# A change to a kernel

A Trainium2 kernel in raw Bass for eight cores. Each change is traced through the code before it is run; then its result is given, and at the end why.

## The inputs

From the reference program:

~~~python
D_MODEL = 1024
BATCH = 4
SEQ = 4096
DEPTH = 1
D_MIX = 2 * D_MODEL
D_POOL = D_MIX // 2
D_MLSTM = D_MIX - D_POOL
POOL_WINDOWS = (2, 4, 8, 16)
N_POOL_GROUPS = len(POOL_WINDOWS)
POOL_GROUP_DIM = D_POOL // N_POOL_GROUPS
N_HEADS = 4
HEAD_DIM = D_MLSTM // N_HEADS
QKV_BLOCK = 4
N_QKV_BLOCKS = D_MLSTM // QKV_BLOCK
CONV_WIDTH = 5
CHUNK = 128
N_DIRS = 2
EPS = 1e-6
NEG_INF = -1e30
def setup_inputs(seed: int = 0) -> dict:
    key = jax.random.key(seed)
    ks = jax.random.split(key, 20)
    nrm = jax.random.normal
    f32 = jnp.float32
    x = nrm(ks[0], (BATCH, SEQ, D_MODEL), f32)
    norm_in_g = 1.0 + 0.1 * nrm(ks[1], (DEPTH, D_MODEL), f32)
    w_in = nrm(ks[2], (DEPTH, D_MODEL, 2 * D_MIX), f32) * D_MODEL ** -0.5
    pool_w = nrm(ks[3], (DEPTH, N_POOL_GROUPS, POOL_GROUP_DIM, POOL_GROUP_DIM), f32) * POOL_GROUP_DIM ** -0.5
    pool_scale = 1.0 + 0.1 * nrm(ks[4], (DEPTH, D_POOL), f32)
    conv_w = nrm(ks[5], (DEPTH, CONV_WIDTH, D_MLSTM), f32) * CONV_WIDTH ** -0.5
    conv_b = 0.01 * nrm(ks[6], (DEPTH, D_MLSTM), f32)
    w_q = nrm(ks[7], (DEPTH, N_QKV_BLOCKS, QKV_BLOCK, QKV_BLOCK), f32) * QKV_BLOCK ** -0.5
    w_k = nrm(ks[8], (DEPTH, N_QKV_BLOCKS, QKV_BLOCK, QKV_BLOCK), f32) * QKV_BLOCK ** -0.5
    w_v = nrm(ks[9], (DEPTH, N_QKV_BLOCKS, QKV_BLOCK, QKV_BLOCK), f32) * QKV_BLOCK ** -0.5
    w_gates = nrm(ks[10], (DEPTH, N_DIRS, 3 * D_MLSTM, 2 * N_HEADS), f32) * (3 * D_MLSTM) ** -0.5
    b_i = 0.1 * nrm(ks[11], (DEPTH, N_DIRS, N_HEADS), f32)
    b_f = jnp.linspace(3.0, 6.0, N_HEADS, dtype=f32) + 0.1 * nrm(ks[12], (DEPTH, N_DIRS, N_HEADS), f32)
    b_gates = jnp.concatenate([b_i, b_f], axis=-1)
    mh_norm_w = 1.0 + 0.1 * nrm(ks[13], (DEPTH, D_MLSTM), f32)
    skip_w = 1.0 + 0.1 * nrm(ks[14], (DEPTH, D_MLSTM), f32)
    w_out = nrm(ks[15], (DEPTH, D_MIX, D_MODEL), f32) * D_MIX ** -0.5
    norm_out_g = 1.0 + 0.1 * nrm(ks[16], (D_MODEL,), f32)
    return {"x": x, "norm_in_g": norm_in_g, "w_in": w_in, "pool_w": pool_w, "pool_scale": pool_scale,
            "conv_w": conv_w, "conv_b": conv_b, "w_q": w_q, "w_k": w_k, "w_v": w_v,
            "w_gates": w_gates, "b_gates": b_gates, "mh_norm_w": mh_norm_w, "skip_w": skip_w,
            "w_out": w_out, "norm_out_g": norm_out_g}
~~~

## The kernel

This version passes the check below. Parts that the changes do not touch are left out, as marked.

~~~python
import numpy as np
import concourse.bass as bass
import concourse.mybir as mybir
from concourse.bass_utils import run_bass_kernel_spmd
F32 = mybir.dt.float32
BF16 = mybir.dt.bfloat16
AF = mybir.ActivationFunctionType
ALU = mybir.AluOpType
D = 1024
SEQ = 4096
NOWN = 2048
EPS = 1e-6
POOL_WINDOWS = (2, 4, 8, 16)
BAND_AT = [0, 130, 262, 398]
BAND_END_AT = [542, 671, 801, 933]
N_BAND = 1072
N_TPE = 9
def merged(*lists):
    placed = []
    for n, elements in enumerate(lists):
        total = sum(w for w, _ in elements) or 1.0
        at = 0.0
        for j, (w, steps) in enumerate(elements):
            placed.append((at / total, n, j, steps))
            at += w
    placed.sort(key=lambda p: p[:3])
    return [s for p in placed for s in p[3]]
def x_list(tiles):
    out = []
    for x in tiles:
        turn = [("xT", x), ("uTd" if x % 2 else "uTa", x)] if x < N_TPE else [("xtr", x)]
        out.append((1.0, ([("xstat", 5)] if x == 5 else []) + [("xn", x)] + ([("xstat", x + 2)] if x < 3 else []) + ([("xdma", x + 3)] if 5 <= x + 3 < 32 else [])))
        ahead = [("xstat", x + 1)] if 5 <= x < 31 else []
        out.append((1.0, turn + ahead + ([("utst", x // 4)] if x % 4 == 3 and x >= 15 else [])))
    return out
def pace(name, i):
    if name == "px":
        return ("mx", 1 + i // 4, 1 + 2 * (i % 4))
    if name == "pz":
        return ("mx", 3 + i // 4, 1 + 2 * (i % 4))
    if name == "mz":
        return ("conv", 7, i)
    if i < 4:
        return ("mx", 7, 2 * i)
    return ("U", 0, 28 + (i - 4) // 4, i % 4)
WO_ROWS = (12, 13, 14, 15, 9, 10, 11, 0, 1, 2, 3)
def paced(steps, names):
    behind = {}
    for name, n in names:
        for i in range(n):
            behind.setdefault(pace(name, i), []).append(("wld", name, i))
    return [s for st in steps for s in [st] + behind.get(st, [])]
# ... lines 53 to 71 left out
def kv_list(T):
    turn = [(0.5, [("cT", T), ("cTa" if T % 2 else "cTd", T)])]
    return turn + [(0.5, [("vt", T, 0)]), (0.5, [("vt", T, 1), ("va1", T)] + ([("vrst", T)] if T >= 16 else []))]
def scan_list(d, T, kv=()):
    upd = T != (31 if d == 0 else 16)
    out = [(0.6, [("S", 0, T), ("srst", T)])] + list(kv) if d == 0 else []
    def u(h):
        return [("U", d, T, h), ("X", d, T, h)] if upd else []
    def cb(h):
        return [("cb", d, T, h)] if upd else []
    def ev(j):
        return [("hf", T, j)] if d == 0 else [("ho", T, 2 * j), ("ho", T, 2 * j + 1)]
# ... lines 84 to 95 left out
        for T in range(4 * b, 4 * b + 4):
# ... lines 97 to 103 left out
    for T in range(4 * b, 4 * b + 4):
        out += scan_list(0, T, kv_list(T + 1) if T % 4 != 3 else ())
    return out
def px_elements(T):
    return [(1.75, [("px", T, 0)]), (1.75, [("px", T, 1)])]
def bulk_list(p):
    first, second = px_elements(2 * p + 1), px_elements(2 * p) if p >= 8 else []
    if p == 15:
        return first + second + [(1.75, [("mz", p, j)] + ([("wld", "wo2")] if j == 3 else [])) for j in range(4)]
    out = first + [(1.75, [("pz", p + 1, 0)]), (1.75, [("pz", p + 1, 1)])]
    out += [(0.35, [("band", p + 1, 0)]), (1.75, [("pz", p + 1, 2)]), (0.35, [("band", p + 1, 1)]), (1.75, [("pz", p + 1, 3)])]
    if p == 7:
        return out + [(0.35, [("band", 8, 2)]), (0.35, [("band", 8, 3)])]
    out += [(0.0, [("ldu", p - 1)]), (0.35, [("band", p + 1, 2)]), second[0], (0.35, [("band", p + 1, 3)]), second[1]]
    return out + [(1.75, [("mz", p, j)]) for j in range(4)]
LENGTH = {"mx": 1.73, "conv": 1.08, "q": 0.25, "gate": 1.6, "gc": 0.7, "vt": 0.22, "cT": 0.45, "S": 0.45, "B": 0.67, "U": 0.25,
# ... lines 120 to 142 left out
    def spread(start, length, elements):
        total, at, out = sum(w for w, _ in elements), 0.0, []
        for w, steps in elements:
            out.append((start + length * at / total, steps))
            at += w
        return out
# ... lines 149 to 154 left out
        for T in range(4 * b, 4 * b + 4):
# ... lines 156 to 164 left out
    def ready(st):
        if st[0] == "U":
            return max(pd, state.get(("vt", st[2]), 0.0))
        if st[0] == "B":
            return max(bb, state.get((0, st[2] - 1, 2 * st[3] + 1), 0.0), state.get(("vt", st[2]), 0.0), state.get(("S", st[2]), 0.0))
        if st[0] == "gc":
            return state.get(("gate", st[1]), 0.0)
        if st[0] == "vt":
            return state.get(("gc", st[1] // 4), 0.0)
        return 0.0
    def first(steps):
        return next((st for st in steps if st[0] in LENGTH), None)
    def allowed(steps):
        return all(n in placed for st in steps for n in needs(st))
# ... lines 179 to 181 left out
        queue = (scan, fill, gates, tiles)[n]
        if n in (0, 2) and first(queue[0][1]) and ready(first(queue[0][1])) > now:
            n = next((m for at, m in heads if m == 1 and at < heads[0][0] + 0.12 or m == 0 and n == 2 and not ready(first(scan[0][1]) or ("none",)) > now), n)
        steps = (scan, fill, gates, tiles)[n].pop(0)[1]
# ... lines 186 to 202 left out
def fa_list(T):
    return [(2.5, [("bn", T)]), (2.0, [("rs", T)]), (0.5, [("nm", T)]), (2.5, [("hn", T)]), (2.8, [("sct", T)]),
            (1.5, [("hT", T), ("ymt", T)]), (5.0, [("ym", T)])]
def fb_list(T):
    return [(3.5, [("wo", T, 0), ("oo", T, 0)]), (4.5, [("wo", T, 1), ("oo", T, 1)]), (1.5, [("osq", T)]), (1.0, [("os", T)]),
            (1.0, [("outt", T), ("outst", T)])]
def last_tiles(bulk):
    pieces = [s for _, e in bulk for s in e]
    assert sorted(pieces) == sorted([("px", 15, i) for i in range(2)] + [(n, 8, j) for n in ("pz", "band") for j in range(4)]), pieces
    placed = [(0.0, [("ldx", 17), ("ldh", 16), ("ldct", 16)])]
    for T, at in ((17, (0.1, 1.2, 2.8, 4.6, 5.8, 7.2, 8.4)), (16, (9.2, 10.0, 10.3, 11.8, 12.6, 13.0, 14.0))):
        placed += [(t, e) for t, (_, e) in zip(at, scan_list(1, T))]
    for T, at in ((18, (0.0, 0.2, 2.6, 2.7, 3.0, 6.3, 8.6)), (17, (9.0, 10.9, 13.4, 13.5, 14.0, 16.0, 18.2)),
                  (16, (14.6, 16.8, 18.4, 18.5, 19.0, 21.5, 24.5))):
        placed += [(t, e) for t, (_, e) in zip(at, fa_list(T))]
    for T, at in ((19, (2.0, 7.0, 10.5, 12.2, 14.0)), (18, (19.5, 23.0, 27.0, 27.2, 29.0)), (17, (26.8, 30.4, 34.2, 34.4, 36.5))):
        placed += [(t, e) for t, (_, e) in zip(at, fb_list(T))]
    placed += [(14.1, [("ldx", 16)])]
    placed += [(t, [("px", 15, i)]) for i, t in enumerate((0.3, 5.0))]
    placed += [(t, [("pz", 8, j)]) for j, t in enumerate((10.3, 12.0, 14.2, 16.5))]
    placed += [(t, [("band", 8, j)]) for j, t in enumerate((13.6, 16.0, 18.3, 18.8))]
    placed += [(34.0, [("wo", 16, 0), ("oo", 16, 0)]), (37.0, [("osqh", 0), ("osh",)]), (37.5, [("wo", 16, 1), ("oo", 16, 1), ("osqh", 1), ("os", 16)])]
    placed += [(40.0, [("outth", 0), ("outsth", 0), ("outth", 1), ("outsth", 1)])]
    return [s for _, e in sorted(placed, key=lambda p: p[0]) for s in e]
def fold_lists(b):
    if b == 0:
        return [(1.0, [])] + [(0.3, [("bdt", i)]) for i in range(24, 32)]
    if b == 1:
        return [(1.5, [("aq", h), ("aqev", h)]) for h in range(2)] + [(0.5, [("ldpw",)])]
    if b == 2:
        return [(1.0, [("pws", g)]) for g in range(4)]
    if b == 3:
        return [(1.0, [("pfold", i)]) for i in range(16)]
    return []
def order():
    folds = [[("bdt", 8 * n + cc) for n in range(3)] for cc in range(8)]
    steps = [("xdma", x) for x in range(5)] + [("gdiag",), ("cd", 0), ("cd", 1), ("xstat", 0), ("grow", 0), ("grow", 1)]
    steps += [s for f in folds[:5] for s in f] + [("xstat", 1), ("fold", 0), ("fold", 1)]
    for x in range(5):
        steps += [s for _, e in x_list([x]) for s in e]
        steps += {0: [("wld", "mx", 1)], 2: [("wld", "mx", 2), ("wld", "mx", 3)]}.get(x, [])
        if x == 0:
            steps += [s for f in folds[5:] for s in f]
        if x < 3:
            steps += [("fold", 2 * x + 2), ("fold", 2 * x + 3)]
    steps += [("foldev",)]
    for b in range(5):
        tiles = x_list([x for x in range(4 * b + 5, 4 * b + 9) if x < 32])
        tiles = [(6.0, [])] + tiles + [(0.5, [])] if b == 0 else tiles + [(1.5, [])]
        steps += merged(a_list(b), b_list(b - 1) if b > 0 else [], tiles, fold_lists(b))
    bulk = []
    for p in range(13, 6, -1):
        bulk += bulk_list(p)
    steps += scan_blocks()
    share = sum(w for w, _ in bulk) / 14
    steps = paced(steps, (("px", 8), ("pz", 8), ("mz", 8), ("out", len(WO_ROWS))))
    steps += [("ldx", 30), ("ldx", 29)]
    for T in range(31, 16, -1):
        steps += [("ldc", T - 1), ("ldqv", T - 1)]
        if T == 17:
            return steps + last_tiles(bulk)
        if T == 30:
            steps += [("ldx", 31)]
        if 16 <= T <= 28:
            steps += [("ldx", T)]
        if T == 30:
            steps += [("ldh", 29)]
        if 17 <= T <= 29:
            steps += [("ldh", T - 1)]
        if T >= 17:
            steps += [("ldct", T - 1)]
        part, w = [], 0.0
        if T >= 30:
            part = bulk_list(14)[8:14] if T == 31 else bulk_list(14)[14:]
        while T < 30 and bulk and (w + bulk[0][0] / 2 <= share * 1.001 or T == 16):
            part.append(bulk.pop(0))
            w += part[-1][0]
        steps += merged(scan_list(1, T) + ([(6.0, [])] if T <= 17 else []), fa_list(T + 1) if T < 31 else [], fb_list(T + 2) if 16 < T < 30 else [], part)
def mm_drain(st):
    kind = st[0]
    return {"grow": ("act", "grow"), "cT": ("act", "cTa") if kind == "cT" and st[1] % 2 else ("dve", "cTd"), "xT": ("dve", "uTd") if kind == "xT" and st[1] % 2 else ("act", "uTa"), "mx": ("act", "mx"),
            "conv": ("act", "conv"), "q": ("dve", "q"), "gate": ("dve", "gb1"), "gc": ("act", "gx"), "vt": ("act", "vt"), "S": ("dve", "SR"), "px": ("act", "px"),
            "pz": ("act", "pz"), "mz": ("act", "mz"), "band": ("dve", "band"), "hT": ("dve", "ymt"), "wo": ("dve", "oo"),
            "aq": ("dve", "aqev"), "pfold": ("act", "pfold")}.get(kind)
class Plan:
    def __init__(self, steps):
        self.steps = steps
        self.nth, self.total = {}, {}
        self.use, self.freed = {}, {"mm": [], "pd": [], "bb": []}
        for st in steps:
            self.total[st[0]] = self.total.get(st[0], 0) + 1
            assert st not in self.nth, st
            self.nth[st] = self.total[st[0]]
            if st[0] == "S":
                self.nth[("SR",) + st[1:]] = self.nth[st]
            kind = st[0]
            if kind == "fold" and st[1] == 0:
                self.take("pd", ("fold",), "dve", ("foldev",))
            elif mm_drain(st):
                engine, drain = mm_drain(st)
                self.take("mm", st, engine, (drain,) + st[1:])
            elif kind == "UU":
                self.take("pd" if st[2] % 2 == 0 else "bb", st, "dve", ("X1",) + st[1:])
            elif kind == "U":
                self.take("pd", st, "dve", ("X",) + st[1:])
            elif kind == "B" and st[1] == 0:
                self.take("bb", st, "dve", ("hf",) + st[2:])
            elif kind == "B":
                self.take("bb", st, "dve", ("ho", st[2], 2 * st[3] + 1))
    def take(self, ring, st, engine, drain):
        self.use[st] = len(self.freed[ring])
        self.freed[ring].append((engine, drain))
class Lane:
    def __init__(self, name, eng, sems, plan):
        self.name, self.eng, self.sems, self.plan = name, eng, sems, plan
        self.seen = {}
    def wait_ge(self, sem, n):
        if n > self.seen.get(sem, 0):
            self.eng.wait_ge(self.sems[sem], n)
            self.seen[sem] = n
    def after(self, engine, *step):
        self.wait_ge(engine + "_" + step[0], self.plan.nth[step])
class Sems(dict):
    def __init__(self, nc):
        super().__init__()
        self.nc = nc
    def __missing__(self, name):
        self[name] = self.nc.alloc_semaphore(name="s_" + name)
        return self[name]
class K:
    pass
def bank_free(pe, ring, depth, st):
    u = pe.plan.use[st]
    if u >= depth:
        engine, drain = pe.plan.freed[ring][u - depth]
        pe.after(engine, *drain)
def mm(lane, k, *st):
    return k.MM[lane.plan.use[st] % 4]
def build_program():
    nc = bass.Bass("TRN2", target_bir_lowering=False)
    k = K()
    def din(name, shape, dt=F32):
        return nc.dram_tensor(name, shape, dt, kind="ExternalInput").ap()
# ... lines 346 to 358 left out
    k.out = nc.dram_tensor("out", [NOWN, D], F32, kind="ExternalOutput").ap()
    def dscr(name, shape, dt):
        return nc.dram_tensor(name, shape, dt, kind="Internal").ap()
# ... lines 362 to 369 left out
    def area(size):
        o = at[0]
        at[0] += (size + 31) // 32 * 32
        return o
    def sb(name, shape, dt, offset):
        return nc.alloc_sbuf_tensor_at("sb_" + name, shape, dt, offset=offset)
    def fresh(name, shape, dt):
        n = 1
        for s in shape[1:]:
            n *= s
        return sb(name, shape, dt, area(n * (4 if dt == F32 else 2)))
# ... lines 381 to 407 left out
    k.CS = [fresh(f"cs{h}", [128, 2, 257], F32) for h in range(4)]
    k.ST = [fresh(f"st{i}", [128, 4, 128], BF16) for i in range(2)]
    k.SR = fresh("sr", [128, 4, 128], BF16)
    k.JUNK = fresh("junk", [128, D], BF16)
    o_cb, o_hf = area(4 * 2 * 1056), area(12352)
    k.CB = [[sb(f"cb{i}_{h}", [128, 2, 257], BF16, o_cb + (i * 4 + h) * 1056) for h in range(4)] for i in range(2)]
    k.HF = [sb(f"hf{i}", [128, D], F32, o_hf + i * 4096) for i in range(2)]
    k.VAR = [sb(f"var{i}", [128, 4, 257], BF16, o_hf + 8192 + i * 2080) for i in range(2)]
    k.HF3 = [k.HF[1], k.HF[0], sb("hf3_2", [128, D], F32, o_hf + 8192)]
    k.BDT = sb("bdt", [128, 24, 128], F32, o_cb)
# ... lines 418 to 433 left out
    k.HN = sb("hn", [128, D], BF16, o + 14336)
    k.CT3 = [sb("ct3_0", [128, D], BF16, o + 16384)]
    o = area(33280)
    k.UT = [sb(f"ut{i}", [128, 8, 528], BF16, o + i * 8448) for i in range(2)]
# ... lines 438 to 450 left out
    k.SMZ = [sb(f"smz{i}", [128, 8, 256], BF16, o + i * 4096) for i in range(2)]
    k.CT3.append(sb("ct3_1", [128, D], BF16, o_gin + 2048))
    k.C3 = [sb(f"c3_{i}", [128, 8, 128], BF16, o + 8192 + i * 2048) for i in range(3)]
    o = area(16384)
    k.QTB = [sb(f"qtb{i}", [128, 4, 8, 128], BF16, o + i * 8192) for i in range(2)]
    k.Q3 = [sb(f"q3_{i}", [128, 8, 128], BF16, o + 8192 + i * 2048) for i in range(2)]
    k.YM = [sb(f"ym{i}", [128, 8, 128], BF16, o + 12288 + i * 2048) for i in range(2)]
    k.WPXT = sb("w_pxt", [128, 8, D], BF16, o)
    o_yp = o
    o = area(8192)
    k.XT += [sb(f"xt{i}", [128, D], F32, o + (i - 3) * 4096) for i in (3, 4)]
    k.CT = [sb(f"ct{i}", [128, D], BF16, o + i * 2048) for i in range(4)]
    k.OO = [sb(f"oo{i}", [128, D], F32, o + i * 4096) for i in range(2)] + [sb("oo2", [128, D], F32, o_oo2)]
    o = area(8320)
    k.VAF = [sb(f"vaf{i}", [128, 4, 257], BF16, o + i * 2080) for i in range(4)]
    k.VA3 = [sb(f"va3_{i}", [128, 4, 257], BF16, o + 4096 + i * 2080) for i in range(2)]
    k.YPT = [sb(f"ypt{i}", [128, 8, 256], BF16, o_yp + i * 4096) for i in range(2)] + [sb("ypt2", [128, 8, 256], BF16, o)]
    k.MM = [nc.alloc_psum_tensor(f"ps_mm{i}", [128, 512], F32) for i in range(4)]
    k.BB = nc.alloc_psum_tensor("ps_bb", [128, 2, 512], F32)
    k.PD = nc.alloc_psum_tensor("ps_pd", [128, 2, 512], F32)
# ... lines 471 to 474 left out
    sp_program(Lane("sp", nc.sync, sems, plan), k)
# ... lines 476 to 482 left out
def nth_of(T, ring):
    return len([t for t in range(16, T + 1) if t % ring == T % ring])
def sp_program(sp, k):
# ... lines 486 to 488 left out
    for kind, *a in sp.plan.steps:
# ... lines 490 to 524 left out
        elif kind == "qst":
            b = a[0]
            sp.after("dve", "q", b, 7)
            e.dma_start(out=k.Q_s[b - 4, :, :].rearrange("p (t c q) -> p t c q", c=8, q=128),
                        in_=k.QTB[b % 2][:, :, :, :]).then_inc(s[f"qst{b % 2}"], 16)
        elif kind == "srst":
            T = a[0]
            sp.after("dve", "SR", 0, T)
            e.dma_start(out=k.SR_s[T - 16, :, :].rearrange("p (h t) -> p h t", t=128), in_=k.SR[:, :, :]).then_inc(s["srst"], 16)
        elif kind == "vrst":
            T = a[0]
            sp.wait_ge("pool_vr", T - 15)
            e.dma_start(out=k.VAR_s[T - 16, :, :].rearrange("p (h e) -> p h e", e=257),
                        in_=k.VAR[T % 2][:, :, :]).then_inc(s[f"vrst{T % 2}"], 16)
        elif kind == "hfst":
            T = a[0]
# ... lines 541 to 547 left out
        elif kind == "ldu":
            p = a[0]
            if p >= 13:
                sp.after("pe", "conv", 6, 7)
                sp.after("pe", "gate", 6)
                sp.after("pe", "vt", 27, 1)
                sp.after("pool", "halo", 7)
            if p <= 12:
                sp.after("pe", "pz", p + 2, 3)
                sp.after("pe", "mz", p + 2, 3)
            if p == 7:
                sp.wait_ge("utst1", 16)
                e.dma_start(out=k.UTP[1][:, :, 128:256], in_=k.UT15_s[:, :, :]).then_inc(s["ldu1"], 16)
            else:
                b = p // 2
                sp.wait_ge(f"utst{b % 2}", {4: 32, 5: 48, 6: 64, 7: 80}[b])
                e.dma_start(out=k.UTP[p % 2][:, :, :], in_=k.UT_s[b - 4, :, p % 2, :, :]).then_inc(s[f"ldu{p % 2}"], 16)
        elif kind == "ldc":
            T = a[0]
            b, i = T // 4, T % 4
            if T >= 28:
                sp.after("pe", "S", 0, 31)
                sp.after("pe", "gate", 7)
                sp.wait_ge("cst1", 32)
            if T <= 28:
                sp.after("pool", "ym", T + 3)
            sp.wait_ge(f"cst{b % 2}", 16 * ((b - 4) // 2 + 1))
            e.dma_start(out=k.C3[T % 3][:, :, :], in_=k.C_s[b - 4, :, i * 1024:(i + 1) * 1024].rearrange("p (c q) -> p c q", q=128)).then_inc(s[f"ldc{T % 3}"], 16)
        elif kind == "ldqv":
            T = a[0]
            b, i = T // 4, T % 4
            sp.after("pe", "B", 0, 31, 1)
            sp.wait_ge("qst1", 32)
            if T <= 29:
                sp.after("pe", "B", 1, T + 2, 1)
            sp.wait_ge(f"qst{b % 2}", 16 * ((b - 4) // 2 + 1))
            e.dma_start(out=k.Q3[T % 2][:, :, :], in_=k.Q_s[b - 4, :, i * 1024:(i + 1) * 1024].rearrange("p (c q) -> p c q", q=128)).then_inc(s[f"ldqv{T % 2}"], 16)
            sp.after("pe", "U", 0, 30, 3)
            if T <= 29:
                sp.after("pe", "U", 1, T + 2, 3)
            sp.wait_ge(f"vrst{T % 2}", 16 * nth_of(T, 2))
            e.dma_start(out=k.VA3[T % 2][:, :, :], in_=k.VAR_s[T - 16, :, :].rearrange("p (h e) -> p h e", e=257)).then_inc(s[f"ldqv{T % 2}"], 16)
            sp.wait_ge("srst", 16 * (T - 15))
            e.dma_start(out=k.ST[T % 2][:, :, :], in_=k.SR_s[T - 16, :, :].rearrange("p (h t) -> p h t", t=128)).then_inc(s[f"ldqv{T % 2}"], 16)
        elif kind == "ldct":
            T = a[0]
            sp.after("pe", "vt", 31, 1)
            sp.after("dve", "xn", 31)
            if T <= 29:
                sp.after("pe", "U", 1, T + 2, 3)
            sp.wait_ge(f"ldc{T % 3}", 16 * (ldx_nth(T) - (1 if T % 3 == 1 else 0)))
            e.dma_start_transpose(out=k.CT3[T % 2][:].rearrange("p (c q) -> p c q", q=128),
                                  in_=k.C3[T % 3][:, :, :].rearrange("p c q -> p (c q)")).then_inc(s[f"ldqv{T % 2}"], 16)
        elif kind == "ldh":
            T = a[0]
            if T == 29:
                sp.wait_ge("vrst0", 128)
                sp.wait_ge("vrst1", 128)
                sp.after("pe", "B", 1, 31, 1)
                sp.after("pe", "U", 1, 31, 3)
            else:
                sp.after("act", "hn", T + 3)
                sp.after("dve", "bn", T + 3)
            sp.wait_ge(f"hfst{T % 2}", 16 * nth_of(T, 2))
            e.dma_start(out=k.HF3[(31 - T) % 3][:], in_=k.HF_s[T - 16, :, :]).then_inc(s[f"ldh{(31 - T) % 3}"], 16)
        elif kind == "ldx":
            T = a[0]
            if T == 31:
                sp.after("pe", "U", 1, 31, 3)
            elif T == 30:
                sp.after("pe", "U", 0, 30, 3)
            elif T == 29:
                sp.after("pe", "vt", 31, 1)
                sp.after("pe", "gate", 7)
                sp.after("pe", "conv", 7, 7)
            else:
                sp.wait_ge(f"outst{T % 3}", 16 * ldx_nth(T + 3))
            e.dma_start(out=k.OO[T % 3][:], in_=k.xl[T * 128:(T + 1) * 128, :]).then_inc(s[f"ldx{T % 3}"], 16)
        elif kind == "outsth":
            half = a[0]
            cols = slice(half * 512, (half + 1) * 512)
            sp.after("dve", "outth", half)
            e.dma_start(out=k.out[0:128, cols], in_=k.OO[1][:, cols]).then_inc(s["outst1"], 16)
        elif kind == "outst":
            T = a[0]
            sp.after("dve", "outt", T)
            e.dma_start(out=k.out[(T - 16) * 128:(T - 15) * 128, :], in_=k.OO[T % 3][:]).then_inc(s[f"outst{T % 3}"], 16)
def ct_free(lane, T):
    if T < 4:
        lane.after("dve", "xn", 4)
    elif T < 20:
        lane.after("pe", "UU", T // 4 - 1 if T < 16 else 3, 3)
    else:
        lane.after("pe", "U", 0, T - 4, 3)
def c_of(lane, k, T):
    if T == 31:
        lane.after("act", "conv", 7, 7)
        return k.CTB[1][:, 3, :, :]
    lane.wait_ge(f"ldc{T % 3}", 16 * (ldx_nth(T) - (1 if T % 3 == 1 else 0)))
    return k.C3[T % 3]
def qv_of(lane, k, T):
    if T == 31:
        lane.after("dve", "q", 7, 7)
        lane.wait_ge("pool_vr", 16)
        lane.after("dve", "SR", 0, 31)
        lane.after("act", "cTa", 31)
        return k.QTB[1][:, 3, :, :], k.VAR[1], k.CT[3], k.SR
    lane.wait_ge(f"ldqv{T % 2}", 64 * ((31 - T) // 2 + (1 - T % 2)))
    return k.Q3[T % 2], k.VA3[T % 2], k.CT3[T % 2], k.ST[T % 2]
def ldx_nth(T):
    return len([t for t in range(T, 32) if t % 3 == T % 3])
def xt_of(x):
    return x if x in (3, 4) else x % 3
def xt_nth(x):
    return len([t for t in range(x + 1) if xt_of(t) == xt_of(x)])
def wait_turned(lane, x):
    if x < N_TPE:
        lane.after(*(("dve", "uTd", x) if x % 2 else ("act", "uTa", x)))
    else:
        lane.wait_ge(f"tr{x % 2}", 16 * sum(2 if t % 4 == 0 else 1 for t in range(N_TPE + (x - N_TPE) % 2, x + 1, 2)))
def wait_u(lane, x):
    wait_turned(lane, x)
    if x >= 1:
        wait_turned(lane, x - 1)
def pool_program(pool, k):
    s, e = pool.sems, pool.eng
    w_in_v = k.w_in.rearrange("(kc p) c -> p kc c", p=128)
    w_out_v = k.w_out.rearrange("(k p) d -> p k d", p=128)
    load_w_mx(pool, k, w_in_v, 0)
    e.memset(k.ONE[:], 1.0).then_inc(s["pool_one"], 1)
    e.memset(k.MH[:], -0.5).then_inc(s["pool_mh"], 1)
    e.memset(k.SUF[:, 3, :], 0.0).then_inc(s["pool_suf3"], 1)
    pool.wait_ge("pool_mh", 1)
    for kind, *a in pool.plan.steps:
        if kind == "xstat":
            x = a[0]
            c = (x % 4) * 4
            pool.after("act", "xstat", x)
            if x >= 4:
                pool.after("dve", "xn", x - 4)
            e.tensor_scalar_add(out=k.SSR[:, c + 1:c + 2], in0=k.SSR[:, c:c + 1], scalar1=EPS).then_inc(s["pool_xms"], 1)
            pool.wait_ge("pool_xms", x + 1)
            e.tensor_tensor(out=k.SSR[:, c + 2:c + 3], in0=k.SSR[:, c + 1:c + 2], in1=k.MH[:, 0:1],
                            op=ALU.pow).then_inc(s["pool_xstat"], 1)
        elif kind == "cd":
            j = a[0]
            pool.wait_ge("dve_idb", 1)
            pool.wait_ge("c_sm", 16)
            e.tensor_tensor(out=k.CD[:, j * 5:(j + 1) * 5, :], in0=k.IDB[:, :].unsqueeze(1).broadcast_to([128, 5, 128]),
                            in1=k.CW[:, j * 5:(j + 1) * 5].unsqueeze(2).broadcast_to([128, 5, 128]), op=ALU.mult).then_inc(s["pool_cd"], 1)
        elif kind == "edge":
            if a[0] == 0:
                e.memset(k.MXT[0][:, :, 0:2], 0.0).then_inc(s["pool_edge"], 1)
            else:
                pool.after("pe", "conv", 5, 7)
                pool.after("pe", "gate", 5)
                pool.after("pe", "vt", 23, 1)
                e.memset(k.MXT[1][:, :, 514:516], 0.0).then_inc(s["pool_edge"], 1)
        elif kind == "halo":
            b = a[0]
            pool.after("act", "mx", b - 1, 7)
# ... lines 709 to 724 left out
        elif kind == "va1":
            T = a[0]
# ... lines 727 to 733 left out
                                op=ALU.mult).then_inc(s["pool_va"], 1)
            else:
                ga = k.GA[:, T - 16, :].unsqueeze(2)
                e.tensor_copy(out=k.VAF[i][:, :, 256:257], in_=ga[:, 0:4, :])
                e.tensor_tensor(out=k.VAF[i][:, :, 0:256], in0=k.VAR[T % 2][:, :, 0:256], in1=ga[:, 0:4, :].broadcast_to([128, 4, 256]),
                                op=ALU.mult).then_inc(s["pool_va"], 1)
                e.tensor_copy(out=k.VAR[T % 2][:, :, 256:257], in_=ga[:, 4:8, :])
                pool.wait_ge("pool_va", T + 1)
                e.tensor_tensor(out=k.VAR[T % 2][:, :, 0:256], in0=k.VAR[T % 2][:, :, 0:256], in1=ga[:, 4:8, :].broadcast_to([128, 4, 256]),
                                op=ALU.mult).then_inc(s["pool_vr"], 1)
        elif kind == "wld":
            if a[0] == "mx":
                pool.wait_ge("xt2" if a[1] == 1 else "xt4", 16)
                load_w_mx(pool, k, w_in_v, a[1])
            elif a[0] == "wo2":
                pool.wait_ge("utst1", 80)
                pool.after("pe", "pz", 15, 3)
                pool.after("pe", "mz", 15, 3)
                e.dma_start(out=k.WO[:, 4:9, :], in_=w_out_v[:, 4:9, :], max_dma_last_dim=4096).then_inc(s["c_wo"], 16)
            else:
                name, i = a
                pool.after("pe", *pace(name, i))
                if name == "px":
                    e.dma_start(out=k.WPXT[:, i, :], in_=k.w_pxT[i * 128:(i + 1) * 128, :], max_dma_last_dim=4096).then_inc(s["c_wpxt"], 16)
                elif name == "pz":
                    if i == 0:
                        e.dma_start(out=k.BND[:], in_=k.bands[:, :], max_dma_last_dim=4096).then_inc(s["c_bnd"], 16)
                    e.dma_start(out=k.WPZ[:, i, :], in_=w_in_v[:, i, D:2 * D], max_dma_last_dim=4096).then_inc(s["c_wpz"], 16)
                elif name == "mz":
                    pool.after("pe", "mx", 7, 7)
                    e.dma_start(out=k.WMZ[:, i, :], in_=w_in_v[:, i, 3 * D:4 * D], max_dma_last_dim=4096).then_inc(s["c_wmz"], 16)
                else:
                    row = WO_ROWS[i]
                    wait_u(pool, 31)
                    pool.after("dve", "xn", 31)
                    if row < 4:
                        pool.wait_ge("utst0", 64)
                    e.dma_start(out=k.WO[:, row, :], in_=w_out_v[:, row, :], max_dma_last_dim=4096).then_inc(s["c_wo"], 16)
        elif kind == "rs":
            T = a[0]
            pool.after("dve", "bn", T)
            if T < 31:
                pool.after("act", "hn", T + 1)
            n = 31 - T
            e.tensor_scalar_add(out=k.RS[:, 0:4], in0=k.MV[:, :, 1], scalar1=EPS).then_inc(s["pool_rs1"], 1)
            pool.wait_ge("pool_rs1", n + 1)
            e.tensor_tensor(out=k.RS[:, 4:8], in0=k.RS[:, 0:4], in1=k.MH[:, 0:4], op=ALU.pow).then_inc(s["pool_rs"], 1)
        elif kind == "sct":
            T = a[0]
            c = c_of(pool, k, T)
            if T == 31:
                pool.wait_ge("cst1", 32)
            else:
                pool.wait_ge(f"ldqv{T % 2}", 64 * ((31 - T) // 2 + (1 - T % 2)))
            e.tensor_tensor(out=c[:, :, :], in0=c[:, :, :], in1=k.SKIP.unsqueeze(2).broadcast_to([128, 8, 128]),
                            op=ALU.mult).then_inc(s["pool_sct"], 1)
        elif kind == "ym":
            T = a[0]
            p, t = T // 2, (T % 2) * 128
            pool.after("pool", "sct", T)
            pool.after("dve", "ymt", T)
            e.tensor_tensor(out=k.TT[:, :, :], in0=k.TT[:, :, :], in1=c_of(pool, k, T)[:, :, :], op=ALU.add).then_inc(s["pool_tadd"], 1)
            pool.wait_ge("pool_tadd", 32 - T)
            pool.after("act", "mz", p, 3)
            if T <= 29:
                pool.after("pe", "wo", T + 2, 1)
            else:
                pool.after("pe", "B", 0, 31, 1)
                pool.wait_ge("qst1", 32)
            e.tensor_tensor(out=k.YM[T % 2][:, :, :], in0=k.TT[:, :, :], in1=k.SMZ[p % 2][:, :, t:t + 128], op=ALU.mult).then_inc(s["pool_ym"], 1)
        elif kind == "osh":
            pool.after("act", "osqh", 0)
            e.tensor_scalar(out=k.SS[:, 6:7], in0=k.SS[:, 4:5], scalar1=1.0 / D, scalar2=EPS,
                            op0=ALU.mult, op1=ALU.add).then_inc(s["pool_osh"], 1)
        elif kind == "os" and a[0] == 16:
            pool.after("act", "osqh", 1)
            pool.after("dve", "outt", 17)
            e.tensor_scalar(out=k.SS[:, 7:8], in0=k.SS[:, 5:6], scalar1=1.0 / D, scalar2=None, op0=ALU.mult).then_inc(s["pool_os1"], 1)
            pool.after("pool", "osh")
            pool.wait_ge("pool_os1", 16)
            e.tensor_tensor(out=k.SS[:, 1:2], in0=k.SS[:, 6:7], in1=k.SS[:, 7:8], op=ALU.add).then_inc(s["pool_os1"], 1)
            pool.wait_ge("pool_os1", 17)
            e.tensor_tensor(out=k.SS[:, 2:3], in0=k.SS[:, 1:2], in1=k.MH[:, 0:1], op=ALU.pow).then_inc(s["pool_os"], 1)
        elif kind == "os":
            T = a[0]
            n = 31 - T
            pool.after("act", "osq", T)
            if T < 31:
                pool.after("dve", "outt", T + 1)
            e.tensor_scalar(out=k.SS[:, 1:2], in0=k.SS[:, 0:1], scalar1=1.0 / D, scalar2=EPS,
                            op0=ALU.mult, op1=ALU.add).then_inc(s["pool_os1"], 1)
            pool.wait_ge("pool_os1", n + 1)
            e.tensor_tensor(out=k.SS[:, 2:3], in0=k.SS[:, 1:2], in1=k.MH[:, 0:1], op=ALU.pow).then_inc(s["pool_os"], 1)
def load_w_mx(pool, k, w_in_v, j):
    pool.eng.dma_start(out=k.WMX[:, :, j * 256:(j + 1) * 256], in_=w_in_v[:, :, 2 * D + j * 256:2 * D + (j + 1) * 256],
                       max_dma_last_dim=4096).then_inc(pool.sems[f"c_wmx{j}"], 16)
def vaf_free(lane, T):
    if 4 <= T < 20:
        lane.after("pe", "UU", T // 4 - 1 if T < 16 else 3, 3)
    elif T >= 20:
        lane.after("pe", "B", 0, T - 4, 1)
        lane.after("pe", "U", 0, T - 4, 3)
def var_free(lane, T):
    if T >= 18:
        lane.wait_ge(f"vrst{T % 2}", 16 * nth_of(T - 2, 2))
    else:
        lane.after("pe", "gc", 3)
        lane.after("pe", "pfold", 15)
def act_program(act, k):
    s, e = act.sems, act.eng
    for kind, *a in act.plan.steps:
# ... lines 845 to 863 left out
        elif kind == "cTa":
            T = a[0]
            act.after("pe", "cT", T)
            ct_free(act, T)
            e.activation(out=k.CT[T % 4][:], in_=mm(act, k, "cT", T).bitcast(BF16)[:, :], func=AF.Copy).then_inc(s["act_cTa"], 1)
        elif kind == "grow":
            half = a[0]
# ... lines 871 to 906 left out
        elif kind == "gx":
            b = a[0]
            GP = mm(act, k, "gc", b)
# ... lines 910 to 941 left out
        elif kind == "vt":
# ... lines 943 to 946 left out
            else:
                var_free(act, T)
            dst = k.VAF[T % 4] if T < 16 else k.VAR[T % 2]
            e.activation(out=dst[:, 2 * half:2 * half + 2, 0:256], in_=mm(act, k, kind, *a)[:].rearrange("p (h e) -> p h e", e=256),
                         func=AF.Copy).then_inc(s["act_vt"], 1)
# ... lines 952 to 984 left out
        elif kind == "hn":
            T = a[0]
# ... lines 987 to 1001 left out
        elif kind == "osq":
            T = a[0]
# ... lines 1004 to 1008 left out
def wait_ut_free(lane, x):
    b = x // 4
    if b == 2:
        lane.after("pe", "mxh", 7)
    elif b > 2:
        lane.after("pe", "mx", b - 2, 7)
    if b >= 5:
        lane.wait_ge(f"utst{b % 2}", {5: 16, 6: 32, 7: 48}[b])
def dve_program(dve, k):
    s, e = dve.sems, dve.eng
    for kind, *a in dve.plan.steps:
# ... lines 1020 to 1038 left out
        elif kind == "cTd":
            T = a[0]
            dve.after("pe", "cT", T)
            ct_free(dve, T)
            e.tensor_copy(out=k.CT[T % 4][:], in_=mm(dve, k, "cT", T).bitcast(BF16)[:, :]).then_inc(s["dve_cTd"], 1)
        elif kind == "gdiag":
            dve.wait_ge("c_idf", 16)
# ... lines 1046 to 1069 left out
        elif kind == "q":
# ... lines 1071 to 1076 left out
            else:
                dve.after("pe", "pfold", 15)
            e.tensor_copy(out=k.QTB[b % 2][:, :, cc, :], in_=mm(dve, k, kind, *a)[:].rearrange("p (t q) -> p t q", q=128)).then_inc(s["dve_q"], 1)
        elif kind == "gb1":
            b = a[0]
# ... lines 1082 to 1086 left out
        elif kind == "gz":
            b = a[0]
            GP = mm(dve, k, "gc", b)
# ... lines 1090 to 1122 left out
        elif kind == "S":
# ... lines 1124 to 1128 left out
            scores = mm(dve, k, "S", d, T)[:].rearrange("p (h t) -> p h t", t=128)
            e.tensor_tensor(out=k.ST[T % 2][:, :, :], in0=scores, in1=k.LF.unsqueeze(1).broadcast_to([128, 4, 128]),
                            op=ALU.mult).then_inc(s["dve_S"], 1)
            dve.wait_ge("srst", 16 * (T - 16))
            e.tensor_tensor(out=k.SR[:, :, :], in0=scores, in1=k.LR.unsqueeze(1).broadcast_to([128, 4, 128]),
                            op=ALU.mult).then_inc(s["dve_SR"], 1)
        elif kind == "dn":
# ... lines 1136 to 1164 left out
        elif kind == "ho":
            T, h = a
            HF = k.HF3[(31 - T) % 3]
# ... lines 1168 to 1174 left out
        elif kind == "bn":
            T = a[0]
            HF = k.HF3[(31 - T) % 3]
# ... lines 1178 to 1187 left out
        elif kind == "nm":
            T = a[0]
# ... lines 1190 to 1192 left out
        elif kind == "ymt":
            T = a[0]
# ... lines 1195 to 1216 left out
        elif kind == "oo":
            T, half = a
            cols = slice(half * 512, (half + 1) * 512)
            dve.after("pe", "wo", T, half)
            dve.wait_ge(f"ldx{T % 3}", 16 * ldx_nth(T))
            e.tensor_tensor(out=k.OO[T % 3][:, cols], in0=mm(dve, k, "wo", T, half)[:], in1=k.OO[T % 3][:, cols], op=ALU.add).then_inc(s["dve_oo"], 1)
        elif kind == "outth":
# ... lines 1224 to 1230 left out
        elif kind == "outt":
            T = a[0]
# ... lines 1233 to 1238 left out
def ypt_of(p):
    return (15 - p) % 3
def u_of(lane, k, p):
    if p == 15:
        wait_u(lane, 31)
        return k.UT[1][:, :, 256:512]
    lane.wait_ge(f"ldu{p % 2}", 16 * ((15 - p) // 2 + (1 if p % 2 == 0 else 0)))
    return k.UTP[p % 2]
def pe_program(pe, k):
    s, e = pe.sems, pe.eng
    for st in pe.plan.steps:
# ... lines 1250 to 1260 left out
        elif kind == "cT":
            T = a[0]
# ... lines 1263 to 1337 left out
                e.matmul(ps[:, 32:64], lhsT=k.ONES, rhs=k.SPL[:, :, :], start=True, stop=True).then_inc(s["pe_gc"], 1)
        elif kind == "vt":
            T, half = a
            b, i = T // 4, T % 4
            pe.after("act", "mx", b, 7)
            if b == 0:
                pe.after("act", "mxh", 7)
            else:
                pe.after("pool", "halo", b)
            pe.after("dve", "bdt", 31)
            ps = mm(pe, k, *st)
            for c4 in range(4):
                cc = half * 4 + c4
                op = e.matmul(ps[:, c4 * 128:(c4 + 1) * 128], lhsT=k.MXT[b % 2][:, cc, 2 + i * 128:130 + i * 128], rhs=k.BDV[:, cc, :],
                              start=True, stop=True)
            op.then_inc(s["pe_vt"], 1)
        elif kind == "UU":
            b, h = a
            bank_free(pe, "pd" if h % 2 == 0 else "bb", 1, st)
            pair = k.PD if h % 2 == 0 else k.BB
            pe.after("dve", "cTd", 4 * b + 2)
            pe.after("act", "cTa", 4 * b + 3)
            pe.wait_ge("pool_va", 4 * b + 4)
            for i in range(4):
                for dc in range(2):
                    op = e.matmul(pair[:, dc, 0:257], lhsT=k.CT[i][:, h * 256 + dc * 128:h * 256 + (dc + 1) * 128], rhs=k.VAF[i][:, h, :],
                                  start=(i == 0), stop=(i == 3))
            op.then_inc(s["pe_UU"], 1)
        elif kind == "S":
            d, T = a
            b, i = T // 4, T % 4
            pe.after("act", "conv", b, 7)
            pe.after("dve", "q", b, 7)
            c, q = k.CTB[b % 2][:, i, :, :], k.QTB[b % 2][:, i, :, :]
            ps = mm(pe, k, *st)
            for h in range(4):
                for dc in range(2):
                    op = e.matmul(ps[:, h * 128:(h + 1) * 128], lhsT=c[:, 2 * h + dc, :], rhs=q[:, 2 * h + dc, :], start=(dc == 0), stop=(dc == 1))
            op.then_inc(s["pe_S"], 1)
        elif kind == "B":
            d, T, j = a
            b, i = T // 4, T % 4
            bank_free(pe, "bb", 1, st)
            inter = not (d == 1 and T == 31)
            before = T - 1 if d == 0 else T + 1
            if inter:
                pe.after("act", "cb", d, before, 2 * j + 1)
            if d == 0:
                pe.wait_ge("pool_va", T + 1)
                pe.after("dve", "S", d, T)
                va, q, sc = k.VAF[T % 4], k.QTB[b % 2][:, i, :, :], k.ST[T % 2]
            else:
                q, va, _, sc = qv_of(pe, k, T)
            for h in (2 * j, 2 * j + 1):
                op = e.matmul(k.BB[:, h % 2, 0:257], lhsT=sc[:, h, :], rhs=va[:, h, :], start=True, stop=not inter)
                if inter:
                    for dc in range(2):
                        op = e.matmul(k.BB[:, h % 2, 0:257], lhsT=q[:, 2 * h + dc, :], rhs=k.CB[before % 2][h][:, dc, :], start=False, stop=(dc == 1))
            op.then_inc(s["pe_B"], 1)
        elif kind == "U":
            d, T, h = a
            bank_free(pe, "pd", 1, st)
            if d == 0:
                pe.wait_ge("pool_va", T + 1)
                pe.after(*(("act", "cTa", T) if T % 2 else ("dve", "cTd", T)))
                ct, va = k.CT[T % 4], k.VAF[T % 4]
            else:
                _, va, ct, _ = qv_of(pe, k, T)
            for dc in range(2):
                op = e.matmul(k.PD[:, dc, 0:257], lhsT=ct[:, h * 256 + dc * 128:h * 256 + (dc + 1) * 128], rhs=va[:, h, :], start=True, stop=True)
            op.then_inc(s["pe_U"], 1)
        elif kind == "fold":
            cc = a[0]
            pe.wait_ge("c_wg", 16)
            pe.after("dve", "bdt", 16 + cc)
            ps = k.PD[:, 0, :]
            e.matmul(ps[:, cc * 16:(cc + 1) * 16], lhsT=k.BDT[:, cc, :], rhs=k.WG[:, cc, :], start=True, stop=False)
            e.matmul(ps[:, cc * 16:(cc + 1) * 16], lhsT=k.BDT[:, 8 + cc, :], rhs=k.WG[:, 8 + cc, :], start=False, stop=True)
            e.matmul(ps[:, 128 + cc * 16:144 + cc * 16], lhsT=k.BDT[:, 16 + cc, :], rhs=k.WG[:, 16 + cc, :],
                     start=True, stop=True).then_inc(s["pe_fold"], 1)
        elif kind == "aq":
            h = a[0]
            pe.after("dve", "bdt", 23)
            ps = mm(pe, k, *st)
            for c4 in range(4):
                cc = 4 * h + c4
                op = e.matmul(ps[:, c4 * 128:(c4 + 1) * 128], lhsT=k.BDT[:, cc, :], rhs=k.BDT[:, 8 + cc, :], start=True, stop=True)
            op.then_inc(s["pe_aq"], 1)
        elif kind == "pfold":
            i = a[0]
            dt, half = i // 2, i % 2
            pe.wait_ge("c_wpxt", 128)
            pe.after("dve", "pws", 3)
            ps = mm(pe, k, *st)
            for g in (2 * half, 2 * half + 1):
                for k2 in range(2):
                    op = e.matmul(ps[:, (g % 2) * 256:(g % 2 + 1) * 256], lhsT=k.WPXT[:, 2 * g + k2, dt * 128:(dt + 1) * 128],
                                  rhs=k.PWS[:, 2 * g + k2, :], start=(k2 == 0), stop=(k2 == 1))
            op.then_inc(s["pe_pfold"], 1)
        elif kind == "px":
            T, half = a
            u = u_of(pe, k, T // 2)
            pe.after("act", "pfold", 15)
            ps = mm(pe, k, *st)
            for kc in range(8):
                op = e.matmul(ps[:], lhsT=u[:, kc, (T % 2) * 128:(T % 2 + 1) * 128], rhs=k.WPX[:, kc, half * 512:(half + 1) * 512],
                              start=(kc == 0), stop=(kc == 7))
            op.then_inc(s["pe_px"], 1)
        elif kind in ("pz", "mz"):
            p, j = a
            u = u_of(pe, k, p)
            pe.wait_ge("c_w" + kind, 128)
            w = k.WPZ if kind == "pz" else k.WMZ
            ps = mm(pe, k, *st)
            for c2 in range(2):
                cc = 2 * j + c2
                for kc in range(8):
                    op = e.matmul(ps[:, c2 * 256:(c2 + 1) * 256], lhsT=w[:, kc, cc * 128:(cc + 1) * 128], rhs=u[:, kc, :],
                                  start=(kc == 0), stop=(kc == 7))
            op.then_inc(s["pe_" + kind], 1)
# ... lines 1458 to 1467 left out
                def part(t, lo, hi, col):
                    return e.matmul(ps[:, o + lo:o + hi], lhsT=k.PX[t % 5][:, cc * 128:(cc + 1) * 128], rhs=k.BND[:, col:col + hi - lo],
                                    start=(c2 == 0 and t == 2 * p), stop=(c2 == 1 and t == 2 * p - 1), skip_group_check=True)
# ... lines 1471 to 1478 left out
        elif kind == "hT":
            T = a[0]
# ... lines 1481 to 1516 left out
def _pvec(v):
    return np.ascontiguousarray(np.asarray(v, np.float32).reshape(-1, 128).T)
_CACHE = {}
def _prep_inputs(x, norm_in_g, w_in, pool_w, pool_scale, conv_w, conv_b, w_q, w_k, w_v, w_gates, b_gates,
# ... lines 1521 to 1534 left out
    bcast = np.concatenate([np.tile(v[None, :], (128, 1)) for v in (f(norm_out_g), f(pool_scale)[0])], 1)
    maps = []
    for core in range(8):
# ... lines 1538 to 1546 left out
        small = np.concatenate([_pvec(f(conv_b)[0]), _pvec(f(mh_norm_w)[0]), _pvec(f(skip_w)[0]), np.ascontiguousarray(np.transpose(cw.reshape(5, 8, 128), (2, 1, 0)).reshape(128, 40)),
                                np.tile(bias16[None, :], (128, 1)), _pvec(f(norm_in_g)[0])], 1)
# ... lines 1549 to 1561 left out
    for core in range(8):
# ... lines 1563 to 1570 left out
~~~

## The check

Each version is built for the chip and then run in the instruction-level simulator with its race detector on. The run must end, and the outputs must be finite and agree with the reference within bounds. A version can fail by a data race, a semaphore race, a deadlock, NaN or inf, wrong values, a read of memory that it has not written, or a refusal by the build. The simulator fills memory that was never written with NaN and refuses most reads of bytes that still belong to an earlier tile.

## Change 1, to the kernel above

~~~diff
--- before.py
+++ after.py
@@ -269,7 +269,7 @@
             steps += [("ldh", 29)]
         if 17 <= T <= 29:
             steps += [("ldh", T - 1)]
-        if T >= 17:
+        if 17 <= T <= 30:
             steps += [("ldct", T - 1)]
         part, w = [], 0.0
         if T >= 30:
@@ -597,7 +597,7 @@
                 sp.after("pe", "U", 1, T + 2, 3)
             sp.wait_ge(f"ldc{T % 3}", 16 * (ldx_nth(T) - (1 if T % 3 == 1 else 0)))
             e.dma_start_transpose(out=k.CT3[T % 2][:].rearrange("p (c q) -> p c q", q=128),
-                                  in_=k.C3[T % 3][:, :, :].rearrange("p c q -> p (c q)")).then_inc(s[f"ldqv{T % 2}"], 16)
+                                  in_=k.C3[T % 3][:, :, :].rearrange("p c q -> p (c q)")).then_inc(s[f"ldct{T % 2}"], 16)
         elif kind == "ldh":
             T = a[0]
             if T == 29:
@@ -613,7 +613,7 @@
         elif kind == "ldx":
             T = a[0]
             if T == 31:
-                sp.after("pe", "U", 1, 31, 3)
+                sp.after("pe", "U", 1, 30, 3)
             elif T == 30:
                 sp.after("pe", "U", 0, 30, 3)
             elif T == 29:
@@ -650,10 +650,18 @@
         lane.after("dve", "q", 7, 7)
         lane.wait_ge("pool_vr", 16)
         lane.after("dve", "SR", 0, 31)
+        return k.QTB[1][:, 3, :, :], k.VAR[1], k.SR
+    lane.wait_ge(f"ldqv{T % 2}", 48 * ((31 - T) // 2 + (1 - T % 2)))
+    return k.Q3[T % 2], k.VA3[T % 2], k.ST[T % 2]
+def ct_of(lane, k, T):
+    if T == 31:
         lane.after("act", "cTa", 31)
-        return k.QTB[1][:, 3, :, :], k.VAR[1], k.CT[3], k.SR
-    lane.wait_ge(f"ldqv{T % 2}", 64 * ((31 - T) // 2 + (1 - T % 2)))
-    return k.Q3[T % 2], k.VA3[T % 2], k.CT3[T % 2], k.ST[T % 2]
+        return k.CT[3]
+    if T == 30:
+        lane.after("dve", "cTd", 30)
+        return k.CT[2]
+    lane.wait_ge(f"ldct{T % 2}", 16 * ((31 - T) // 2))
+    return k.CT3[T % 2]
 def ldx_nth(T):
     return len([t for t in range(T, 32) if t % 3 == T % 3])
 def xt_of(x):
@@ -784,7 +792,7 @@
             if T == 31:
                 pool.wait_ge("cst1", 32)
             else:
-                pool.wait_ge(f"ldqv{T % 2}", 64 * ((31 - T) // 2 + (1 - T % 2)))
+                pool.wait_ge(f"ldqv{T % 2}", 48 * ((31 - T) // 2 + (1 - T % 2)))
             e.tensor_tensor(out=c[:, :, :], in0=c[:, :, :], in1=k.SKIP.unsqueeze(2).broadcast_to([128, 8, 128]),
                             op=ALU.mult).then_inc(s["pool_sct"], 1)
         elif kind == "ym":
@@ -1387,7 +1395,7 @@
                 pe.after("dve", "S", d, T)
                 va, q, sc = k.VAF[T % 4], k.QTB[b % 2][:, i, :, :], k.ST[T % 2]
             else:
-                q, va, _, sc = qv_of(pe, k, T)
+                q, va, sc = qv_of(pe, k, T)
             for h in (2 * j, 2 * j + 1):
                 op = e.matmul(k.BB[:, h % 2, 0:257], lhsT=sc[:, h, :], rhs=va[:, h, :], start=True, stop=not inter)
                 if inter:
@@ -1402,7 +1410,8 @@
                 pe.after(*(("act", "cTa", T) if T % 2 else ("dve", "cTd", T)))
                 ct, va = k.CT[T % 4], k.VAF[T % 4]
             else:
-                _, va, ct, _ = qv_of(pe, k, T)
+                _, va, _ = qv_of(pe, k, T)
+                ct = ct_of(pe, k, T)
             for dc in range(2):
                 op = e.matmul(k.PD[:, dc, 0:257], lhsT=ct[:, h * 256 + dc * 128:h * 256 + (dc + 1) * 128], rhs=va[:, h, :], start=True, stop=True)
             op.then_inc(s["pe_U"], 1)
~~~

### Trace

1. Hunks in order.
 - `order()`: `if T >= 17` becomes `if 17 <= T <= 30`, so `("ldct", 30)` disappears.
 - `ldct`: the increment moves from `ldqv{T % 2}` to new `ldct{T % 2}`; the source is C3, the destination CT3.
 - `ldx` 31: the wait moves from U(1,31,3) to U(1,30,3); it writes OO[1].
 - `qv_of` loses the CT return and counts 48; new `ct_of` gives CT[3], CT[2] or CT3.
 - `sct`: its wait on `ldqv` drops from multiples of 64 to multiples of 48; it rewrites C3 in place.
 - B and U unpack three values, and U calls `ct_of`.

2. Which `ldct` steps remain? The iteration T=31 emits none, and T=30 down to 18 emit 29 down to 17. T=17 returns before that line, but `last_tiles` begins with `("ldx", 17), ("ldh", 16), ("ldct", 16)`. So the transposes are 29..16: odd 29..17, seven on `ldct1`; even 28..16, seven on `ldct0`.

3. Do the new counts match? `ldqv` issues three DMAs of 16, thus 48 a turn. T=30: 48*(0+1)=48, the first on `ldqv0`. T=29: 48*1, the first on `ldqv1`. T=17: 48*7=336, the seventh odd one. T=16: 48*(7+1)=384, the eighth even one. For `ct_of`: T=29 gives 16, T=28 gives 16*(3//2)=16, T=18 gives 96 (28,26,...,18 is six), T=17 gives 112. All are reached, and none is short. The name `ldct0` or `ldct1` is made by `Sems.__missing__`.

4. Can two transposes on one `ldct` semaphore be mixed up? For T<=29, `ldct` has `sp.after("pe", "U", 1, T + 2, 3)`, and U(1,T+2) itself waited for the transpose of T+2, if that exists. For T=29 and 28 there is no earlier one on the semaphore. Only one is in flight per semaphore.

5. Does U(1,30) read live data from CT[2]? CT[2] sits at o+4096, written by `cTd` for T=30, and `ct_of` waits `lane.after("dve", "cTd", 30)`. No later T shares slot 2 in CT. The overlaying OO[1] also begins at o+4096 and covers CT[2] and CT[3]. Its first load is `ldx` 31, which now waits U(1,30,3); PE matmuls complete in order, so U(1,31) is also behind it. OO[0] covers CT[0], CT[1] and is loaded by `ldx` 30 after U(0,30,3), past the readers of T=28 and 29. This one is closed by the `ldx` line.

6. Does that later wait on SP deadlock? SP's iteration T=30 runs ldc 29, ldqv 29, `ldx` 31, ldh 29, ldct 29. U(1,30) needs ldqv 30 (issued in iteration 31) and CT[2], and B(1,30) needs cb of 31. HF for 30 and 31 stays on chip, as the only ldh steps are 29 and below. The merged fa_list(31) uses `cst1`, mz 15 and on-chip data, and the part `bulk_list(14)[14:]` is mz 14, whose `ldu` came earlier. fb_list(31), which needs `ldx` 31, is in iteration 29. No printed PE or DVE step before U(1,30,3) needs a load queued behind `ldx` 31. scan_list is partly left out, but its printed lines show no such load. No cycle seen.

7. The removed `ldct` 30 took its waits on vt 31, xn 31 and ldc0 along. `Lane.seen` only drops waits already made, and later users call `after` for themselves: `ldct` 29 repeats vt 31 and xn 31. Nothing is lost there.

8. Now `sct`. It writes `out=c[:, :, :]` over C3[T%3], which `ldct` T reads. Before, 64 per turn included the transpose's 16; 48 covers only Q3, VA3 and ST. Is the read of C3 otherwise complete before the write? For T=29..17, U(1,T,·) waits in `ct_of` for the transpose. X(1,T,·) drains U on DVE, in the iteration of T, while `bn` T comes in the next iteration (or, for T=17, at 9.0 after the scan pieces ending at 8.4). DVE runs its queue in order, `rs` waits `pool.after("dve", "bn", T)`, and `sct` follows `rs` on Pool. So transpose, U, X, bn, rs, sct form a chain. T=30 has no transpose; T=31 uses CTB. These trips close.

9. T=16 is different: `upd = T != (31 if d == 0 else 16)` is false for d=1, so `u(h)` returns an empty list and there is no U(1,16,·). Yet `("ldct", 16)` is issued. It reads C3[16%3=1] and increments `ldct0` to 112. Who waits for `ldct0` >= 112? `ct_of` is called only by U, with at most 96 on `ldct0`, at T=18. `sct` 16 waits `ldc1` through `c_of` (the load of C3[1]), and `ldqv0` >= 384, reached by the three loads of ldqv 16 alone. Its predecessors, rs 16 and bn 16, follow B(1,16), which takes q, va, sc but not ct.

10. Could another path order it? SP issues `ldct` 16 after U(1,18,3) and the ldc wait, then goes on without waiting for its completion. Later SP DMAs (`ldx` 16, `outst`) are separate transfers; the Trainium skill's DMA page says completion is not FIFO per issuing engine and that the completion semaphore is the ordering an author has. Nor does Pool wait on any of those before `sct` 16. Thus the DMA read of C3[1] and the Pool write of C3[1] are unordered, on every schedule. In time `sct` 16 is at 19.0 against 0.0, so the values would probably be right, and CT3[0] of 16 has no reader anyway; a race detector goes by order.

11. Remaining places: B and U unpack three values from a three-value return. `sct` still uses legal SBUF operands on Pool. The transpose streams all remain on SP.

12. Weighing: counts, aliasing of OO[1] with CT[2], and SP order close. The one open fault is certain: the leftover `ldct` 16 reads C3[1] while `sct` 16 may rewrite it, since the 48-count wait no longer includes the transpose and no U(1,16) stands in for it. The forecast is a data race on that SBUF buffer.

Verdict before the run: it fails with a data race (chance of passing: 8 in 100).

### Result

The version failed with a data race.

~~~text
RaceCondition: Single-core race (core 0)
WRITE(sb_c3_1_134) without proper synchronization with prior op READ(sb_c3_1_134) that updates s_ldct0 to 112, but this WRITE only waited on s_ldct0 >= 96. The prior op is SDMA packets on HWDGE queue of SP (qSPDynamicHW) engines 0,1,2,3,4,5,6,7,8,9,10,11,12,13,14,15 (#255 on engine 0).
Prior Instruction I-687 :  SP DmaTransposeAnt out=[dt.bfloat16@sb_ct3_0_111_set:[[1024, 128], [128, 8], [1, 128]]] in=[dt.bfloat16@sb_c3_1_134_set:[[1024, 128], [1, 1024]]] tile_src_rows=16 tile_src_cols=128  update:S[s_ldct0]+=16
Current Instruction I-1485 :  PL TensorTensor out=[dt.bfloat16@sb_c3_1_134_set:[[1024, 128], [1, 1024]]] in=[dt.bfloat16@sb_c3_1_134_set:[[1024, 128], [1, 1024]], dt.float32@sb_sm_51_set+16:[[88, 128], [1, 8], [0, 128]]] op=AluOpType.mult  update:S[s_pool_sct]++1
~~~

## Trying a fix

Steps 9 and 10 found this fault: I-687 is `ldct` 16, whose read of C3[1] brings `s_ldct0` to 112, and I-1485 is `sct` 16, ordered only after 96. CT3 has no reader for T=16, so dropping that transpose suffices.

~~~diff
--- before.py
+++ after.py
@@ -210,5 +210,5 @@
     pieces = [s for _, e in bulk for s in e]
     assert sorted(pieces) == sorted([("px", 15, i) for i in range(2)] + [(n, 8, j) for n in ("pz", "band") for j in range(4)]), pieces
-    placed = [(0.0, [("ldx", 17), ("ldh", 16), ("ldct", 16)])]
+    placed = [(0.0, [("ldx", 17), ("ldh", 16)])]
     for T, at in ((17, (0.1, 1.2, 2.8, 4.6, 5.8, 7.2, 8.4)), (16, (9.2, 10.0, 10.3, 11.8, 12.6, 13.0, 14.0))):
         placed += [(t, e) for t, (_, e) in zip(at, scan_list(1, T))]
~~~

Without `ldct` 16, nothing but the load touches C3[1] before `sct` 16, and `c_of` waits for that load. The counts hold: `ct_of` needs at most 96 on `ldct0`, the six transposes 28 to 18, and `ldqv0` still reaches 384. The waits dropped from SP guard only the removed transfer; `ldx` 16 keeps its `outst1` wait. The remaining risk is a left-out line, or a fault after I-1485 that the race hid. Chance of passing: 93 in 100.

The patched version passed the check.

The pass confirms that dropping `ldct` 16 cures the race in the simulator; the patched version was not run on a chip. It gives up only a transfer with no printed reader, and adds no wait. "nothing but the load touches C3[1] before `sct` 16" holds for block 16 alone: blocks 28, 25, 22 and 19 used that buffer earlier. A wait in `sct` 16 for 112 on `ldct0` would order the same pair, but it would keep a transfer with no printed reader.

## Why change 1 failed

Before the change, `sct` 16 waited for 64*8 = 512 on `ldqv0`, a total that included the transpose, so its read of the buffer was over before the multiply in place. The rule is that a write must be ordered after a prior read; the message applies it, and the Trainium skill says that a DMA's completion is known only by its semaphore's full count. On a chip the missing order is real, yet only the unread `CT3[0]` of block 16 is at risk.

The trace in hindsight. The forecast was right, and step 9 decided it. Step 8's chain is borne out for blocks 29 to 17: the patched version passes while `sct` has no wait of its own on `ldct0` or `ldct1`, though the X and bn waits are left out. Steps 5 and 6 gain as well, since the patched version keeps `ldx` 31 where the change had it and runs to the end with neither a race nor a deadlock. The trace named no second fault, and the pass shows none.

To carry over. When one DMA of a group gets its own semaphore, list every waiter that relied on the old total, including in-place writers of the DMA's source, and check the last trip, where the new semaphore's usual waiter may not exist.
